# A change to a kernel

A Trainium2 kernel in Tile. Each change is traced through the code before it is run; then its result is given, and at the end why.

## The inputs

From the reference program:

~~~python
D_MODEL = 1024
BATCH = 1
SEQ = 512
DEPTH = 2
D_MIX = D_MODEL
FOX_HEADS = 8
FOX_HEAD_DIM = 64
FOX_WIDTH = FOX_HEADS * FOX_HEAD_DIM
Q_BLOCK = 128
S5_WIDTH = D_MIX - FOX_WIDTH
S5_GROUP = 16
S5_GROUPS = S5_WIDTH // S5_GROUP
S5_STATE = 64
EVEN_IN = 3 * FOX_WIDTH + FOX_HEADS + S5_WIDTH
MLSTM_HEADS = 8
MLSTM_HEAD_DIM = D_MIX // MLSTM_HEADS
MLSTM_CHUNK = 64
CONV_WIDTH = 4
ODD_IN = 4 * D_MIX + 2 * MLSTM_HEADS
N_GROUPS = 4
EXPERTS_PER_GROUP = 4
N_EXPERTS = N_GROUPS * EXPERTS_PER_GROUP
EXPERT_TOP_K = 2
D_EXPERT = 256
DN_ALPHA = (2 * DEPTH) ** 0.25
DN_BETA = (8 * DEPTH) ** -0.25
N_EVEN = (DEPTH + 1) // 2
N_ODD = DEPTH // 2
LN_EPS = 1e-5
kernel_name = 'fox_s5_mlstm_hmoe_deepnorm_trunk'
~~~

The reference program's inputs, by name, type and shape:

~~~text
x: float32 [1, 512, 1024]
ln_g: float32 [2, 2, 1024]
ln_b: float32 [2, 2, 1024]
even_w_in: float32 [1, 1024, 2056]
fox_f_bias: float32 [1, 8]
s5_a_re: float32 [1, 32, 64]
s5_a_im: float32 [1, 32, 64]
s5_log_dt: float32 [1, 32]
s5_b_re: float32 [1, 32, 64, 16]
s5_b_im: float32 [1, 32, 64, 16]
s5_c_re: float32 [1, 32, 16, 64]
s5_c_im: float32 [1, 32, 16, 64]
s5_d: float32 [1, 32, 16]
s5_w_glu: float32 [1, 512, 512]
s5_b_glu: float32 [1, 512]
even_w_out: float32 [1, 1024, 1024]
odd_w_in: float32 [1, 1024, 4112]
mlstm_conv_w: float32 [1, 4, 2048]
mlstm_conv_b: float32 [1, 2048]
mlstm_i_bias: float32 [1, 8]
mlstm_f_bias: float32 [1, 8]
odd_w_out: float32 [1, 1024, 1024]
moe_w_group: float32 [2, 1024, 4]
moe_b_group: float32 [2, 4]
moe_w_expert: float32 [2, 4, 1024, 4]
moe_b_expert: float32 [2, 4, 4]
moe_w_gate: float32 [2, 16, 1024, 256]
moe_w_up: float32 [2, 16, 1024, 256]
moe_w_down: float32 [2, 16, 256, 1024]
~~~

## The kernel

This version passes the check below. Parts that the changes do not touch are left out, as marked.

~~~python
from contextlib import ExitStack
import numpy as np
import concourse.bass as bass
import concourse.tile as tile
from concourse import mybir
from concourse.masks import make_identity
F32 = mybir.dt.float32
F32R = mybir.dt.float32r
BF16 = mybir.dt.bfloat16
I32 = mybir.dt.int32
AF = mybir.ActivationFunctionType
ALU = mybir.AluOpType
AX = mybir.AxisListType
PSUM = bass.MemoryType.PSUM
DRAM = bass.MemoryType.DRAM
ALPHA = 4.0 ** 0.25
EPS = 1e-5
MAGIC = 12582912.0
LOG2E = 1.4426950408889634
TWO_PI = 6.283185307179586
S5_AT = 1, 1, 2
# ... lines 22 to 27 stand in the diff
    out = []
    rest = value
    for b in bits[:-1]:
        m = np.floor(np.log2(abs(rest)))
        q = 2.0 ** (b - 1 - m)
        p = np.round(rest * q) / q
        out.append(float(p))
        rest -= p
    out.append(_f(rest))
# ... lines 37 to 39 left out
class Trunk:
    def __init__(self, ctx, tc, I, out, dbg=None, stop=None):
        self.tc, self.nc, self.I, self.out = tc, tc.nc, I, out
# ... lines 43 to 45 left out
        self.ahead = []
        self.n = 0
        self.later = []
        def pool(name, bufs=1, **kw):
            return ctx.enter_context(tc.tile_pool(name=name, bufs=bufs, **kw))
# ... lines 51 to 53 left out
        self.dr = pool("dram", space=DRAM)
        self.consts()
    BUFS = {"raw": 1, "raw2": 1, "wh": 2, "wl": 2, "x8": 4, "ca": 2, "s2": 9, "a": 9,
            "t": 5, "pt": 8, "xr": 4}
    def t(self, tag, shape, dtype=F32):
        self.n += 1
        return self.sp.tile(shape, dtype, tag=tag, bufs=self.BUFS[tag], name=f"{tag}_{self.n}")
    def sm(self, tag, shape, dtype=F32, bufs=2):
        self.n += 1
        return self.sp.tile(shape, dtype, tag=tag, bufs=bufs, name=f"{tag}_{self.n}")
    def p(self, tag, shape, dtype=F32):
        self.n += 1
        return self.ps.tile(shape, dtype, tag=tag, bufs=2,
                            name=f"{tag}_{self.n}")
# ... lines 68 to 70 left out
    def consts(self):
        nc, cp, I = self.nc, self.cp, self.I
# ... lines 73 to 80 left out
        nc.gpsimd.affine_select(mf, mf, pattern=[[-1, 128]], compare_op=ALU.is_ge,
                                fill=-1e30, base=0, channel_multiplier=1)
# ... lines 83 to 86 left out
        nc.gpsimd.affine_select(mg, mg, pattern=[[1, 128]], compare_op=ALU.is_ge,
                                fill=-1e30, base=0, channel_multiplier=-1)
# ... lines 89 to 92 left out
        nc.gpsimd.affine_select(tr, tr, pattern=[[1, 128]], compare_op=ALU.is_gt,
                                fill=0.0, base=0, channel_multiplier=-1)
# ... lines 95 to 100 left out
        for i in range(2):
            for base in (-64 * i, -64 * i - 32):
                nc.gpsimd.affine_select(sl[:, i], sl[:, i], pattern=[[-1, 8]], compare_op=ALU.not_equal,
                                        fill=1.0, base=base, channel_multiplier=1)
# ... lines 105 to 117 left out
        nc.gpsimd.affine_select(self.low, self.low, pattern=[[0, 5], [1, 4], [-1, 4]],
                                compare_op=ALU.is_gt, fill=0.0, base=0, channel_multiplier=0)
        self.eoff = cp.tile([128, 16], F32, name="eoff")
        nc.gpsimd.iota(self.eoff, pattern=[[1, 16]], base=0, channel_multiplier=0,
                       allow_small_or_imprecise_dtypes=True)
        self.rover = cp.tile([128, 4], F32, name="rover")
        nc.gpsimd.iota(self.rover, pattern=[[128, 4]], base=2048, channel_multiplier=1,
                       allow_small_or_imprecise_dtypes=True)
        self.rgap = cp.tile([128, 4], F32, name="rgap")
        nc.vector.tensor_scalar(self.rgap, self.rover, -1.0, 2560.0, op0=ALU.mult, op1=ALU.add)
        self.iota1 = cp.tile([128, 128], F32, name="iota1")
        nc.gpsimd.iota(self.iota1, pattern=[[1, 128]], base=1, channel_multiplier=0,
# ... lines 130 to 136 stand in the diff
        nc, cp = self.nc, self.cp
        rw = self.t("t", [128, 2, 8, 20])
        nc.gpsimd.dma_start(rw, self.I["rw"].rearrange("p l (k j) -> p l k j", k=8))
        lc = self.t("t", [128, 2, 2, 8])
        nc.gpsimd.dma_start(lc, self.I["lnc"])
        rb = self.t("t", [128, 2, 20])
        nc.gpsimd.dma_start(rb, self.I["rb"])
        self.rw = cp.tile([128, 2, 8, 20], F32, name="rw")
        self.rs = cp.tile([128, 2, 20], F32, name="rs")
        self.rb = cp.tile([128, 2, 20], F32, name="rb")
        sums = self.t("t", [128, 2, 2, 20])
        for l in range(2):
# ... lines 149 to 151 left out
            for i, w in enumerate((self.rw, rw)):
                nc.vector.tensor_reduce(sums[:, i, l], w[:, l].rearrange("p k j -> p j k"), axis=AX.X, op=ALU.add)
        ps = self.p("sm", [128, 2, 2, 20])
        nc.tensor.matmul(ps.rearrange("p a b c -> p (a b c)"), lhsT=self.ones.to_broadcast([128, 128]),
                         rhs=sums.rearrange("p a b c -> p (a b c)"), start=True, stop=True)
        nc.vector.tensor_scalar(self.rs, ps[:, 0], -1.0, None, op0=ALU.mult)
        nc.vector.tensor_tensor(self.rb, ps[:, 1], rb, op=ALU.add)
    def zero_rows(self, i):
        nc = self.nc
        z = self.t("t", [128, 512])
        nc.gpsimd.memset(z, 0.0)
        if i == 0:
# ... lines 164 to 170 stand in the diff
        if i < NLAST:
            nc.sync.dma_start(last[:, 2 * i:2 * i + 2, :], z[:, None, :].to_broadcast([128, 2, 512]))
    def split(self, h, l, src, scale=None, eng=None):
        nc = self.nc
        if scale is None:
            a = nc.scalar.copy(h, src)
            b = (eng or nc.vector).tensor_sub(l, src, h.bitcast(F32))
            return a, b
        else:
            nc.scalar.activation(h, src, AF.Copy, scale=scale)
            nc.vector.scalar_tensor_tensor(l, src, scale, h.bitcast(F32),
                                           op0=ALU.mult, op1=ALU.subtract)
    def prefetch(self, shape, *a, **kw):
        self.ahead.append(self.load_piece(shape, *a, fresh=True, **kw))
    def load_piece(self, shape, htag="wh", ltag="wl", rtag="raw", eng=None, fresh=False, chunks=None, at=None, deps=None):
        nc = self.nc
        if self.ahead and not fresh:
            return self.ahead.pop(0)
        src = self.I["w"][self.piece_i if at is None else at]
        self.piece_i += at is None
        if rtag == "a":
            n = shape[1] // 2
            raws = [self.t("a", [128, 1024]) for _ in range(2)]
# ... lines 194 to 197 left out
            for i, raw in enumerate(raws):
                cs = np.s_[:, i * n:(i + 1) * n, :]
                self.split(h[cs], l[cs], raw.rearrange("p (a b) -> p a b", a=n), eng=eng)
            return h, l
        raw = self.t(rtag, [128, 2048])
# ... lines 203 to 205 left out
        if chunks is None:
            nc.sync.dma_start(raw, src)
            for ins, d in zip(self.split(h, l, rv, eng=eng), deps or ()):
                self.after(ins, [d])
        else:
            sv = src.rearrange("p (a b) -> p a b", a=shape[1])
            n = shape[1] // 4
            for c in range(4):
                cs = np.s_[:, c * n:(c + 1) * n, :]
                nc.sync.dma_start(rv[cs], sv[cs])
                chunks(c)
                self.split(h[cs], l[cs], rv[cs])
        return h, l
    def mm3(self, ps, a, b, first, last, ai, bi):
        nc = self.nc
        aH, aL = a
        bH, bL = b
        nc.tensor.matmul(ps, lhsT=aH[ai], rhs=bH[bi], start=first, stop=False)
        nc.tensor.matmul(ps, lhsT=aH[ai], rhs=bL[bi], start=False, stop=False)
        nc.tensor.matmul(ps, lhsT=aL[ai], rhs=bH[bi], start=False, stop=last)
# ... lines 226 to 237 left out
        V = self.nc.vector
# ... lines 239 to 246 left out
    def ln_apply(self, y, gb, mu, rs):
        V = self.nc.vector
        g, b = gb
        for i in range(2):
            h = np.s_[:, i * 512:(i + 1) * 512]
            V.scalar_tensor_tensor(y[h], y[h], mu, g[h], op0=ALU.subtract, op1=ALU.mult)
            V.scalar_tensor_tensor(y[h], y[h], rs, b[h], op0=ALU.mult, op1=ALU.add)
    def ln_sums(self, y, s, gb, pool):
        nc = self.nc
        V = nc.vector
        g, b = gb
        mu = self.sm("lnmu", [128, 1], bufs=4)
        V.tensor_scalar(mu, s[:, 0:1], s[:, 1:2], -1.0 / 1024, op0=ALU.add, op1=ALU.mult)
        yield
        q = self.sm("lns", [128, 2], bufs=4)
        for i in range(2):
            junk = self.t("t", [128, 512])
            nc.scalar.activation(junk, y[:, i * 512:(i + 1) * 512], AF.Square, bias=mu, accum_out=q[:, i:i + 1])
        ve = self.sm("lnve", [128, 1])
        V.tensor_scalar(ve, q[:, 0:1], q[:, 1:2], 1.0 / 1024, op0=ALU.add, op1=ALU.mult)
        V.tensor_scalar(ve, ve, EPS, None, op0=ALU.add)
        rs = self.rstd(ve)
        V.tensor_tensor(mu, mu, rs, op=ALU.mult)
        yield
        for i in range(2):
            h = np.s_[:, i * 512:(i + 1) * 512]
            self.last_act = nc.scalar.activation(y[h], y[h], AF.Identity, scale=rs, bias=mu)
            self.last_ln = V.tensor_tensor(y[h], y[h], g[h], op=ALU.mult)
            (nc.gpsimd if i in pool else V).tensor_tensor(y[h], y[h], b[h], op=ALU.add)
        yield
    def proj_T(self, w, cols, x):
        ps = self.p("pj", [128, 512])
        for k in range(8):
            self.mm3(ps, w, (x[k // 4][0], x[k // 4][1]), k == 0, k == 7,
                     np.s_[:, k, cols], np.s_[:, k % 4, :])
        return ps
    def proj_tok(self, x, evac, eng=None):
        w = self.load_piece([128, 8, 256], eng=eng)
        for tp in range(2):
            ps = self.p("pj", [128, 2, 256])
            for i in range(2):
                tb = 2 * tp + i
                for k in range(8):
                    self.mm3(ps[:, i, :], x[k // 4], w, k == 0, k == 7,
                             np.s_[:, k % 4, tb * 128:(tb + 1) * 128], np.s_[:, k, :])
            evac(tp, ps)
            yield
    def gate_rows(self, w, x, m):
        ps = self.p("sm", [m, 512])
        for k in range(8):
            self.mm3(ps, w, x[k // 4], k == 0, k == 7, np.s_[:, k, :], np.s_[:, k % 4, :])
        return ps
    def small_w(self, name, m):
        nc = self.nc
        raw = self.t("t", [128, 8 * 40])
# ... lines 302 to 304 left out
        self.split(h[:, :, :m], l[:, :, :m], raw[:, :8 * m].rearrange("p (a b) -> p a b", a=8))
        return h[:, :, :m], l[:, :, :m]
    def log_sigmoid(self, z):
# ... lines 308 to 313 left out
        nc.scalar.activation(ln, e, AF.Ln, bias=1.0)
        nc.vector.scalar_tensor_tensor(z, z, 0.0, ln, op0=ALU.min, op1=ALU.subtract)
        return z
    def row_pair(self, src, name):
# ... lines 318 to 320 left out
        nc.scalar.activation(r[0:8], src, AF.Copy, scale=-1.0)
# ... lines 322 to 324 left out
    def mixer0(self):
        nc = self.nc
        x = [(self.t("x8", [128, 4, 512], F32R), self.t("x8", [128, 4, 512], F32R)) for _ in range(2)]
        raw = [self.t("ca", [128, 4, 512]) for _ in range(2)]
        def load_x(c):
            for i in (2 * c, 2 * c + 1):
                q, k = i // 4, i % 4
                nc.sync.dma_start(raw[q][:, k, :], self.I["xT"][q][:, k, :])
                sp = self.split(x[q][0][:, k, :], x[q][1][:, k, :], raw[q][:, k, :])
                if i == 0:
                    self.first_x = sp[1]
        ud = [self.dr.tile([8, 128, 64], F32, name=f"ud{b}") for b in range(4)]
        for half in range(2):
# ... lines 338 to 341 left out
            for c in range(2):
                ps = self.proj_T(w, np.s_[c * 128:(c + 1) * 128], x)
# ... lines 344 to 349 left out
        fb = self.sm("gb", [8, 1], bufs=1)
# ... lines 351 to 359 left out
        next(st[0])
        v = []
        for half in range(2):
            vv = []
            def evac_v(tp, ps):
                vt = self.t("a", [128, 2, 2, 256], F32R)
                self.split(vt[:, 0], vt[:, 1], ps)
# ... lines 367 to 369 left out
        self.ca = (self.t("ca", [128, 4, 512], F32R), self.t("ca", [128, 4, 512], F32R))
        yt = []
        next(st[0])
        next(st[1])
        atts = []
        for pr in range(4):
# ... lines 376 to 378 left out
            for slot, last_att in enumerate(self.fox_pair(pr, x, v, cneg)):
                if slot:
                    atts.append(last_att)
                if slot == S5_AT[0]:
                    yt.append(next(st[pr]))
                if slot == S5_AT[1] and pr < 3:
                    next(st[pr + 1])
                if slot == S5_AT[2] and pr < 2:
                    next(st[pr + 2])
        self.D("y5", yt[0][0])
        cb, last_s5 = self.glu(yt, atts[0])
        cat = [self.ca, cb]
        self.D("catH", self.ca[0].bitcast(F32))
        self.out_proj(cat, self.I["x"], 0, [last_att, last_s5])
    def fox_pair(self, pr, x, v, cneg):
# ... lines 394 to 396 left out
        self.split(qT[:, 0, :], qT[:, 1, :], self.proj_T(w, np.s_[0:128], x), scale=0.125)
        kT = self.t("a", [128, 2, 512], F32R)
        self.split(kT[:, 0, :], kT[:, 1, :], self.proj_T(w, np.s_[128:256], x))
        yield
        for hh in range(2):
            h = 2 * pr + hh
            hs = np.s_[(h % 4) * 64:(h % 4 + 1) * 64]
            rs = slice(hh * 64, hh * 64 + 64)
            P = []
            for qb in range(4):
                n = (qb + 1) * 128
                qs = slice(qb * 128, n)
# ... lines 409 to 415 left out
                mx = self.sm("foxm", [128, 1], bufs=4)
                nc.vector.tensor_reduce(mx, sc[:, :n], axis=AX.X, op=ALU.max, negate=True)
                p_ = self.t("t", [128, 512])
                r = self.sm("foxr", [128, 1], bufs=4)
                nc.scalar.activation(p_[:, :n], sc[:, :n], AF.Exp, bias=mx, accum_out=r)
# ... lines 421 to 424 left out
            for kb in range(4):
# ... lines 426 to 431 left out
                self.split(pH[:, lo:], pL[:, lo:], tp[:, lo:])
                vv = v[h // 4][kb // 2][:, :, kb % 2, hs]
                self.mm3(po[:, lo:], (vv[:, 0], vv[:, 1]), (pH, pL), kb == 0, kb == 3, np.s_[:, :], np.s_[:, lo:])
            nc.scalar.copy(self.ca[0][rs, pr, :], po)
            yield nc.vector.tensor_sub(self.ca[1][rs, pr, :], po, self.ca[0][rs, pr, :].bitcast(F32))
# ... lines 437 to 465 left out
    def s5_params(self):
        nc, I, T, cp = self.nc, self.I, self.s5_tmp, self.cp
        V = nc.vector
        prm = self.s5prm
        are, aim, ldt = prm[:, 0, :], prm[:, 1, :], prm[:, 2, :]
        box, at = self.t("raw2", [128, 2048]), [0]
# ... lines 472 to 479 left out
        V.tensor_tensor(ad, are, dt, op=ALU.mult)
        ph = T()
        V.tensor_tensor(ph, aim, dt, op=ALU.mult)
# ... lines 483 to 485 left out
        V.tensor_scalar(n, n, MAGIC, None, op0=ALU.subtract)
# ... lines 487 to 489 left out
        V.tensor_scalar(x, ph, 0.5, None, op0=ALU.mult)
        x2 = T()
        V.tensor_tensor(x2, x, x, op=ALU.mult)
# ... lines 493 to 504 left out
        V.scalar_tensor_tensor(sh, sq, 1.0, x, op0=ALU.add, op1=ALU.mult)
        ch = T()
        V.tensor_scalar(ch, cq, 1.0, None, op0=ALU.add)
        co = T()
        V.tensor_tensor(co, sh, sh, op=ALU.mult)
        V.tensor_scalar(co, co, -2.0, 1.0, op0=ALU.mult, op1=ALU.add)
        si = T()
        V.scalar_tensor_tensor(si, sh, 2.0, ch, op0=ALU.mult, op1=ALU.mult)
# ... lines 513 to 520 left out
        V.tensor_tensor(lim, mag, si, op=ALU.mult)
# ... lines 522 to 524 left out
        V.tensor_tensor(den, are, are, op=ALU.mult)
        d2 = T()
        V.tensor_tensor(d2, aim, aim, op=ALU.mult)
        V.tensor_tensor(den, den, d2, op=ALU.add)
# ... lines 529 to 531 left out
        V.tensor_tensor(a1, num, are, op=ALU.mult)
        V.tensor_tensor(a2, lim, aim, op=ALU.mult)
        V.tensor_tensor(a1, a1, a2, op=ALU.add)
        V.tensor_tensor(ZR, a1, den, op=ALU.mult)
        V.tensor_tensor(a1, lim, are, op=ALU.mult)
        V.tensor_tensor(a2, num, aim, op=ALU.mult)
        V.tensor_tensor(a1, a1, a2, op=ALU.subtract)
        V.scalar_tensor_tensor(ZI, a1, sgn2, den, op0=ALU.mult, op1=ALU.mult)
# ... lines 540 to 556 left out
        V.tensor_tensor(R8, mag, mag, op=ALU.mult)
        V.tensor_tensor(R8, R8, R8, op=ALU.mult)
        V.tensor_tensor(R8, R8, R8, op=ALU.mult)
# ... lines 560 to 577 left out
        dT = self.sm("s5d", [16, 32], bufs=1)
# ... lines 579 to 583 left out
    def s5_batch(self, b, ud):
        nc, I, s5 = self.nc, self.I, self.s5
        V, G = nc.vector, nc.gpsimd
        E = V if b == 0 else G
        gs = np.s_[b * 8:(b + 1) * 8]
        bc = self.sm("s5bc", [128, 4, 8, 16], bufs=1)
        nc.sync.dma_start(bc, I["s5bc"][b])
        Bst, Bsw, Cst, Csw = (bc[:, i, :, :] for i in range(4))
        A, Asw, C1, C2 = (self.sm(n, [128, 8, 16], bufs=1) for n in ("s5A", "s5Aw", "s5C1", "s5C2"))
        tm = self.sm("s5pw", [128, 8, 16], bufs=2)
# ... lines 594 to 603 left out
        def outer(out, tr, ti, m1, m2):
            sh = [128, 4, 8, 16]
            for h in range(2):
                g4 = slice(h * 4, h * 4 + 4)
# ... lines 608 to 628 left out
        dd = self.sm("s5pw", [16, 8, 16], bufs=2)
        G.tensor_tensor(dd, self.ident[0:16, None, 0:16].to_broadcast([16, 8, 16]),
                        s5["dT"][:, gs][:, :, None].to_broadcast([16, 8, 16]), op=ALU.mult)
        TT = self.t("xr", [128, 8, 128])
        last = G.memset(TT, 0.0)
# ... lines 634 to 644 left out
        U = self.t("s2", [128, 8, 64])
        nc.sync.dma_start(U, ud.rearrange("s (c g) j -> (s c) g j", g=8))
        C = self.t("s2", [128, 8, 64])
        S = self.t("s2", [128, 8, 64])
        t1 = self.t("s2", [128, 8, 64])
        t2 = self.t("s2", [128, 8, 64])
# ... lines 651 to 655 left out
        self.after(G.tensor_tensor(v4(t1), lo(c0), hi(c1), op=ALU.mult), [last] if b == 0 else [])
# ... lines 657 to 661 left out
        yield
# ... lines 663 to 665 left out
        sw = self.t("s2", [128, 8, 64])
        nc.scalar.copy(sw[0:64], bp[64:128])
        nc.scalar.copy(sw[64:128], bp[0:64])
        V.tensor_tensor(t1, C, bp, op=ALU.mult)
        V.tensor_tensor(t2, S, sw, op=ALU.mult)
        V.tensor_tensor(t1, t1, t2, op=ALU.subtract)
# ... lines 672 to 676 left out
        XH = self.t("s2", [128, 8, 64])
        G.memset(XH[:, :, 0:1], 0.0)
        V.tensor_tensor(t1, C, t2, op=ALU.mult)
        V.tensor_tensor(sw, S, sw, op=ALU.mult)
# ... lines 681 to 685 left out
        ys = self.t("s2", [128, 8, 64])
        nc.scalar.copy(ys, yp)
        yd = self.dr.tile([8, 128, 64], F32, name=f"yd5_{b}")
        nc.sync.dma_start(yd.rearrange("s (c g) j -> (s c) g j", g=8), ys)
        yield
        yt = self.t("s2", [128, 8, 64])
# ... lines 692 to 695 left out
        V.tensor_scalar(q, q, 0.044715, 1.0, op0=ALU.mult, op1=ALU.add)
        G.tensor_tensor(q, q, yt, op=ALU.mult)
        nc.scalar.activation(q, q, AF.Tanh, scale=0.7978845608028654)
        V.scalar_tensor_tensor(yt, q, 1.0, yt, op0=ALU.add, op1=ALU.mult)
        hl = self.t("a", [128, 2, 512], F32R)
        self.split(hl[:, 0, :], hl[:, 1, :], yt)
        yield yt, hl
    def glu(self, yt, dep):
        nc = self.nc
        w = self.load_piece([128, 4, 512])
        bg = self.sm("bglu", [128, 4], bufs=1)
        nc.sync.dma_start(bg, self.I["bglu"])
        self.after(nc.vector.tensor_scalar(bg, bg, 0.5, None, op0=ALU.mult), [dep])
        out = []
        for ct in range(4):
            ps = self.p("pj", [128, 512])
            for k in range(4):
                hl = yt[k][1]
                self.mm3(ps, w, (hl[:, 0, :], hl[:, 1, :]), k == 0, k == 3,
                         np.s_[:, k, ct * 128:(ct + 1) * 128], np.s_[:, :])
            th = self.t("t", [128, 512])
            nc.scalar.activation(th, ps, AF.Tanh, scale=0.25, bias=bg[:, ct:ct + 1])
            nc.vector.scalar_tensor_tensor(th, th, 1.0, yt[ct][0], op0=ALU.add, op1=ALU.mult)
            h = self.t("s2", [128, 512], F32R)
            l = self.t("s2", [128, 512], F32R)
            tv = th.rearrange("p (s j) -> p j s", s=8)
            hv = h.rearrange("p (j s) -> p j s", s=8)
            lv = l.rearrange("p (j s) -> p j s", s=8)
            nc.scalar.activation(hv, tv, AF.Copy, scale=0.25)
            last = nc.vector.scalar_tensor_tensor(lv, tv, 0.25, hv.bitcast(F32), op0=ALU.mult, op1=ALU.subtract)
            out.append((h, l))
        return out, last
# ... lines 728 to 731 left out
    def out_proj(self, cat, xsrc, lnid, deps):
# ... lines 733 to 742 left out
        first = iter(())
        for tb in range(4):
            ts = np.s_[tb * 128:(tb + 1) * 128]
            lp = self.p("sm", [20, 128])
            y = self.xr[tb]
            for n in range(2):
                ns = np.s_[n * 512:(n + 1) * 512]
                ps = self.p("pj" if n == 0 else "mm", [128, 512])
                for k in range(8):
                    c = cat[k // 4]
                    if isinstance(c, list):
                        a, ai = c[k % 4], np.s_[:, ts]
                    else:
                        a, ai = c, np.s_[:, k % 4, ts]
                    self.mm3(ps, a, W[k // 2], k == 0, k == 7, ai, np.s_[:, k % 2, ns])
                xt = y[:, ns]
                nc.vector.scalar_tensor_tensor(xt, xt, ALPHA, ps, op0=ALU.mult, op1=ALU.add)
            if tb == 3:
                first = self.dispatch_first()
                next(first)
            for n in range(2):
# ... lines 764 to 766 left out
                yT = self.t("s2", [128, 4, 128])
# ... lines 768 to 777 left out
    def route(self, tb, layer, gb, lT, mu, rs, first):
        nc = self.nc
        V = nc.vector
# ... lines 781 to 784 left out
        for _ in first:
            pass
        xs = (self.t("a", [128, 1024], F32R), self.t("a", [128, 1024], F32R))
        lg = self.sm("rlg", [128, 5, 4])
        lf = lg.rearrange("p a b -> p (a b)")
        V.scalar_tensor_tensor(lf, self.rs[:, layer], mu, lp, op0=ALU.mult, op1=ALU.add)
        V.scalar_tensor_tensor(lf, lf, rs, self.rb[:, layer], op0=ALU.mult, op1=ALU.add)
# ... lines 792 to 795 left out
        gt = self.sm("rgt", sh, BF16, bufs=1)
        eq = self.sm("req", sh, BF16, bufs=1)
        V.tensor_tensor(gt, lj, li, op=ALU.is_gt)
        V.tensor_tensor(eq, lj, li, op=ALU.is_equal)
        V.tensor_tensor(eq, eq, self.low, op=ALU.mult)
        V.tensor_tensor(gt, gt, eq, op=ALU.add)
        rk = self.sm("rrk", [128, 5, 4])
        V.tensor_reduce(rk, gt, axis=AX.X, op=ALU.add)
        mx = self.sm("rmx", [128, 5])
        V.tensor_reduce(mx, lg, axis=AX.X, op=ALU.max)
        ex = self.sm("rex", [128, 5, 4])
        V.tensor_tensor(ex, lg, mx[:, :, None].to_broadcast([128, 5, 4]), op=ALU.subtract)
        nc.scalar.activation(ex, ex, AF.Exp)
        gsel = self.sm("rgs", [128, 4])
        V.tensor_scalar(gsel, rk[:, 0, :], 0.0, None, op0=ALU.is_equal)
# ... lines 811 to 819 stand in the diff
            self.pos = self.sm("rpos", [128, 4, 2], I32)
        self.selbs.append(selb)
        self.xs.append(xs)
        cnt = self.p("sm", [128, 16])
        for i in range(tb + 1):
# ... lines 825 to 831 stand in the diff
        v = self.sm("rv", [128, 16])
        V.scalar_tensor_tensor(v, cnt, 16.0, self.eoff, op0=ALU.mult, op1=ALU.add)
        sv = self.sm("rsv", [128, 16])
        rows = self.rows[:, tb]
        ssum = self.sm("rss", [128, 1])
        V.scalar_tensor_tensor(sv, v, 1.0, s16, op0=ALU.mult, op1=ALU.mult, accum_out=ssum)
        V.tensor_reduce(rows[:, 0:1], sv, axis=AX.X, op=ALU.max)
        V.tensor_tensor(rows[:, 1:2], ssum, rows[:, 0:1], op=ALU.subtract)
        pos = self.pos[:, tb]
# ... lines 841 to 847 stand in the diff
                               op0=ALU.mult, op1=ALU.mult, accum_out=es)
        V.tensor_tensor(es, es, gs, op=ALU.mult)
        V.reciprocal(es, es)
# ... lines 851 to 858 stand in the diff
            if tb < 2 or tb == 2 and r == 0:
                scatter(r)
            else:
                self.later.append(lambda r=r: scatter(r, tb < 3))
        if tb == 3:
            tot = self.p("sm", [128, 16])
            for i in range(4):
                nc.tensor.matmul(tot, lhsT=self.onesb, rhs=self.selbs[i], start=i == 0, stop=i == 3)
            mc = self.sm("rmc", [1, 1], I32)
            V.tensor_reduce(mc, tot[0:1, :], axis=AX.X, op=ALU.max)
# ... lines 869 to 873 left out
    def sources(self):
        V = self.nc.vector
        T = lambda dt=F32: self.sm("rsr", [128, 4, 2], dt, bufs=4)
        rows, d, last, e = self.rows, T(), T(), T(I32)
        V.tensor_scalar(e, self.pos, 15, None, op0=ALU.bitwise_and)
        V.tensor_scalar(last, e, 15.5 - NLAST, None, op0=ALU.is_ge)
        V.scalar_tensor_tensor(last, rows, 2047.5, last, op0=ALU.is_lt, op1=ALU.mult)
        V.tensor_copy(d[:, :, 0], self.rover)
        V.scalar_tensor_tensor(d[:, :, 1], rows[:, :, 0], 2047.5, self.rgap, op0=ALU.is_ge, op1=ALU.mult)
        V.tensor_tensor(d[:, :, 1], d[:, :, 1], self.rover, op=ALU.add)
        V.tensor_tensor(d, d, rows, op=ALU.subtract)
        V.scalar_tensor_tensor(d, rows, 2047.5, d, op0=ALU.is_ge, op1=ALU.mult)
        V.tensor_tensor(rows, rows, d, op=ALU.add)
        V.tensor_scalar(d, rows, -1.0, 2560.0, op0=ALU.mult, op1=ALU.add)
        V.tensor_tensor(d, d, last, op=ALU.mult)
        V.tensor_tensor(rows, rows, d, op=ALU.add)
        self.src = self.sm("rsrc", [128, 4, 2], I32)
# ... lines 891 to 893 left out
    def moe_piece(self, base, i, j):
        return self.load_piece([128, 2, 1024] if i % 3 == 2 else [128, 4, 512], *self.MOE_TAGS[j % 2],
                               "raw2" if j == 3 else self.MOE_RAW[(j - (j > 3)) % 3], at=base + i,
                               eng=self.nc.gpsimd if i % 3 == 2 and i < 42 or i in (42, 45) else None,
                               deps=self.routed if j == 3 else None)
    def hidden(self, gu):
        nc = self.nc
        th = self.t("t", [128, 256])
        nc.scalar.activation(th, gu[:, 0:256], AF.Tanh, scale=0.5)
        nc.vector.scalar_tensor_tensor(th, th, 1.0, gu[:, 0:256], op0=ALU.add, op1=ALU.mult)
        nc.vector.scalar_tensor_tensor(th, th, 0.5, gu[:, 256:512], op0=ALU.mult, op1=ALU.mult)
        tp = self.p("sm", [128, 2, 128])
# ... lines 906 to 908 left out
    def tok_T(self, x):
        for q in range(2):
            tp = self.p("tp", [128, 4, 128])
            for k in range(4):
                kk = q * 4 + k
                self.nc.tensor.transpose(tp[:, k, :], x[:, kk * 128:(kk + 1) * 128], self.ident)
            yield q, tp
    def dispatch(self, cms, ks, back=None):
# ... lines 917 to 928 left out
        for m in range(n // 128 if back is not None else 0):
# ... lines 930 to 935 left out
            back.append(o)
        for q in range(8 // ks):
            tp = self.p("tp", [128, ks, n])
            for k in range(ks):
                cs = slice((q * ks + k) * 128, (q * ks + k + 1) * 128)
                for tb in range(4):
                    for i in range(2):
                        nc.tensor.matmul(tp[:, k, :], lhsT=self.xs[tb][i][:, cs], rhs=ohs[tb],
                                         start=tb + i == 0, stop=tb + i == 4)
            yield q, tp
    def dispatch_first(self):
# ... lines 947 to 954 left out
        for q in range(4):
            tp = self.p(("pj", "mm")[q % 2], [128, 2, 256])
            self.banks.append(tp)
            for k in range(2):
                cs = slice((2 * q + k) * 128, (2 * q + k + 1) * 128)
                for tb in range(3):
                    for i in range(2):
                        nc.tensor.matmul(tp[:, k, :], lhsT=self.xs[tb][i][:, cs], rhs=ohs[tb],
                                         start=k + tb + i == 0, stop=False)
                yield
    def onehots(self, oh, tb):
        for m in range(2):
            self.nc.vector.tensor_scalar(oh[:, m * 128:(m + 1) * 128], self.iota1, self.cm[tb][:, m:m + 1], None,
                                         op0=ALU.is_equal)
    def dispatch_rest(self):
        for q, tp in enumerate(self.banks):
            for k in range(2):
                cs = slice((2 * q + k) * 128, (2 * q + k + 1) * 128)
                for i in range(2):
                    self.nc.tensor.matmul(tp[:, k, :], lhsT=self.xs[3][i][:, cs], rhs=self.oh3,
                                          start=False, stop=k + i == 2)
            yield q, tp
    def pair_parts(self, p, out, back=None):
        cms = [[c[:, e:e + 1] for c in self.cm] for e in (2 * p, 2 * p + 1)]
        for q, tp in self.dispatch(cms, 2, back) if p else self.dispatch_rest():
            if p % 2:
                hl = [self.t("s2", [128, 2, 256], F32R) for _ in range(2)]
            else:
                if q % 2 == 0:
                    full = [self.t("xr", [128, 4, 256], F32R) for _ in range(2)]
# ... lines 985 to 1031 stand in the diff
                yo = (self.t("a", [128, 1024], F32R), self.t("a", [128, 1024], F32R))
                last.append(yo)
            for n in range(2):
                ns = np.s_[n * 512:(n + 1) * 512]
                ps = self.p("mm", [128, 512])
                for k in range(2):
                    self.mm3(ps, hT, w, k == 0, k == 1, np.s_[:, k, :], np.s_[:, k, ns])
                if e < 16 - NLAST:
                    nc.scalar.activation(yo[:, ns], ps, AF.Copy, scale=c)
                else:
                    self.split(yo[0][:, ns], yo[1][:, ns], ps, scale=c)
            if e < 16 - NLAST:
                nc.scalar.dma_start(yd[e], yo)
            if e == 15 - NLAST:
                self.gather()
                gb = self.load_ln(2 * layer + 1)
        self.piece_i += 48
        return back, last, gb
    def gather(self):
        nc = self.nc
        for tb in range(4):
            self.xr[tb] = self.t("xr", [128, 1024])
            nc.scalar.activation(self.xr[tb], self.xs[tb][0].bitcast(F32), AF.Copy, scale=ALPHA)
            nc.vector.scalar_tensor_tensor(self.xr[tb], self.xs[tb][1].bitcast(F32), ALPHA, self.xr[tb],
                                           op0=ALU.mult, op1=ALU.add)
        for r in range(2):
            for tb in range(4):
                nc.gpsimd.indirect_dma_start(
                    out=self.xr[tb], out_offset=None, in_=self.yd[:, :],
                    in_offset=bass.IndirectOffsetOnAxis(ap=self.src[:, tb, r:r + 1], axis=0),
                    compute_op=ALU.add)
    def overflow(self, layer, base):
# ... lines 1064 to 1066 left out
        with self.tc.If(rv > 128):
            cs = self.dr.tile([128, 4, 16], F32, name=f"cs{layer}")
            for tb in range(4):
                nc.sync.dma_start(cs[:, tb, :], self.cm[tb])
# ... lines 1071 to 1074 left out
            for tb in range(4):
                for r in range(2):
                    nc.gpsimd.indirect_dma_start(
                        out=self.co[:, :], in_=self.ses[tb], in_offset=None,
                        out_offset=bass.IndirectOffsetOnAxis(ap=self.pos[:, tb, r:r + 1], axis=0))
            cd = self.co.rearrange("(q p e) c -> q e p c", p=128, e=16)
            for r in range(1, 4):
                with self.tc.For_i(0, 16, 1) as e:
                    def chunk(q, k):
                        w = self.t("t", [128, 512])
                        nc.sync.dma_start(w, self.I["w"][bass.ds(e * 3 + (base + q), 1), :, k * 512:(k + 1) * 512]
# ... lines 1086 to 1088 left out
                    nc.sync.dma_start(cc, cs[:, :, bass.ds(e, 1)].rearrange("p a b -> p (a b)"))
                    cb = self.sm("ocb", [128, 1])
                    nc.sync.dma_start(cb, cd[r, bass.ds(e, 1), :, bass.ds(e, 1)].rearrange("a p c -> (a p) c"))
                    nc.vector.tensor_scalar(cc, cc, 128.0 * r, None, op0=ALU.subtract)
                    gu = self.p("sm", [128, 512])
                    for q, tp in self.dispatch([[cc[:, tb:tb + 1] for tb in range(4)]], 4):
                        xT = self.t("t", [128, 4, 128])
                        nc.vector.tensor_copy(xT, tp)
                        for k in range(4):
                            nc.tensor.matmul(gu, lhsT=xT[:, k, :], rhs=chunk(q, k),
                                             start=q == 0 and k == 0, stop=q == 1 and k == 3)
                    tp = self.hidden(gu)
                    hT = self.t("pt", [128, 2, 128])
                    nc.vector.tensor_copy(hT, tp)
                    for n in range(2):
# ... lines 1104 to 1107 left out
                        nc.vector.tensor_scalar(yo, ps, cb, None, op0=ALU.mult)
                        nc.sync.dma_start(yds[n][r - 1, bass.ds(e, 1)].rearrange("a p d -> (a p) d"), yo)
            src = self.sm("osrc", [128, 4, 2], I32, bufs=1)
            nc.vector.tensor_scalar(src, self.pos, 2047, 0, op0=ALU.subtract, op1=ALU.max)
            own = self.yd[2048:2560, :].rearrange("(a p) d -> a p d", p=128)
            for tb in range(4):
                for n in range(2):
                    ys = []
                    for r in range(2):
                        ys.append(self.t("t", [128, 512]))
                        nc.gpsimd.indirect_dma_start(
                            out=ys[r], out_offset=None, in_=self.yo[n][:, :],
                            in_offset=bass.IndirectOffsetOnAxis(ap=src[:, tb, r:r + 1], axis=0))
                    nc.vector.tensor_tensor(ys[0], ys[0], ys[1], op=ALU.add)
                    nc.sync.dma_start(own[tb][:, n * 512:(n + 1) * 512], ys[0])
    def moe(self, layer, done):
        nc = self.nc
        back, last, gb = self.experts(layer)
        ln = []
        for tb in range(6):
            if tb < 4:
                x = self.xr[tb]
                s = self.sm("lnsm", [128, 2], bufs=4)
                for n in range(2):
                    ns = np.s_[n * 512:(n + 1) * 512]
                    ps = self.p("pj" if n == 0 else "mm", [128, 512])
                    for i in range(NLAST):
                        for j in range(2):
                            nc.tensor.matmul(ps, lhsT=back[i][:, tb * 128:(tb + 1) * 128], rhs=last[i][j][:, ns],
# ... lines 1137 to 1140 left out
                next(ln[tb])
            if 0 < tb < 5:
                next(ln[tb - 1])
            if tb > 1:
                next(ln[tb - 2])
                if tb == 2 and layer == 0:
                    self.prefetch([128, 8, 256], deps=(self.last_act, self.last_ln))
                done(tb - 2, self.xr[tb - 2])
    def x_parts(self):
        self.x = [(self.t("x8", [128, 4, 512], F32R), self.t("x8", [128, 4, 512], F32R)) for _ in range(2)]
    def x_T(self, tb, x):
        if tb == 0:
            self.x_parts()
        for q, tp in self.tok_T(x):
            qs = np.s_[:, :, tb * 128:(tb + 1) * 128]
            self.split(self.x[q][0][qs], self.x[q][1][qs], tp)
    def mlstm_gates(self, x):
        nc = self.nc
        V = nc.vector
        w = self.small_w("ifw", 40)
        ps = self.gate_rows(w, x, 40)
        bias = self.sm("gb1", [8, 2], bufs=1)
        nc.sync.dma_start(bias[:, 0:1], self.I["ib"])
        nc.sync.dma_start(bias[:, 1:2], self.I["fb1"])
        z = self.t("t", [8, 512])
        V.tensor_scalar(z, ps[32:40], bias[:, 1:2], None, op0=ALU.add)
# ... lines 1167 to 1170 left out
        V.scalar_tensor_tensor(a, ps[0:8], bias[:, 0:1], Fc, op0=ALU.add, op1=ALU.subtract)
        Gm = self.t("t", [8, 512])
        V.tensor_tensor_scan(Gm, a, a, 0.0, op0=ALU.max, op1=ALU.max)
        self.ng = self.t("s2", [128, 512], F32R)
        nc.gpsimd.memset(self.ng.bitcast(F32), 0.0)
        for src, p in ((Gm, 0), (Fc, 64)):
            if p:
                V.tensor_tensor(Fc, Fc, Gm, op=ALU.add)
            nc.scalar.activation(self.ng[p:p + 8], src, AF.Copy, scale=-1.0)
            V.scalar_tensor_tensor(self.ng[p + 32:p + 40], src, -1.0, self.ng[p:p + 8].bitcast(F32),
                                   op0=ALU.mult, op1=ALU.subtract)
        tp = self.p("tp", [128, 4, 8])
        for tb in range(4):
            nc.tensor.transpose(tp[:, tb, :], a[:, tb * 128:(tb + 1) * 128], self.ident[0:8, 0:8])
        self.acol = self.sm("acol", [128, 4, 8], bufs=1)
        nc.scalar.copy(self.acol, tp)
    def conv_silu(self, ps, i):
        nc = self.nc
        V = nc.vector
        y = self.t("t", [128, 512])
        nc.scalar.activation(y, ps, AF.Identity, scale=self.cw[:, i, 3:4], bias=self.cb[:, i:i + 1])
# ... lines 1192 to 1196 left out
        V.scalar_tensor_tensor(y, th, 1.0, y, op0=ALU.add, op1=ALU.mult)
        o = self.t("a", [128, 2, 512], F32R)
        self.split(o[:, 0, :], o[:, 1, :], y)
        return o
    def mixer1(self):
        nc = self.nc
        x = self.x
        self.cw = self.sm("cw", [128, 16, 4], bufs=1)
        nc.sync.dma_start(self.cw, self.I["cw"])
        self.cb = self.sm("ccb", [128, 16], bufs=1)
        nc.sync.dma_start(self.cb, self.I["cb"])
        self.ca = (self.t("ca", [128, 4, 512], F32R), self.t("ca", [128, 4, 512], F32R))
        cb = []
        vs, ths, qk = {}, {}, {}
        def load_v(pr):
            vs[pr] = v = []
            def evac_v(tp, ps):
                vt = self.t("a", [128, 2, 2, 256], F32R)
                self.split(vt[:, 0], vt[:, 1], ps)
                v.append(vt)
            return self.proj_tok(x, evac_v, nc.gpsimd)
        def load_o(pr):
            w = self.load_piece([128, 8, 256], eng=nc.gpsimd, deps=(self.last_act, self.last_pow) if pr == 0 else None)
            ths[pr] = self.t("a", [128, 2, 512])
            for hh in range(2):
                nc.scalar.activation(ths[pr][:, hh, :], self.proj_T(w, np.s_[hh * 128:(hh + 1) * 128], x),
                                     AF.Tanh, scale=0.5)
                yield
        def load_qk(h):
            w = self.load_piece([128, 8, 256], eng=nc.gpsimd)
            qk[h] = []
            for i in range(2):
                qk[h].append(self.conv_silu(self.proj_T(w, np.s_[i * 128:(i + 1) * 128], x), 8 * i + h))
                yield
# ... lines 1231 to 1234 left out
        for h in range(8):
            W = []
            fill = load_qk(h + 1) if h < 7 else iter(())
            for i in self.mlstm_scores(h, *qk.pop(h), W):
                if i in QK_AT:
                    next(fill, None)
            if h == 6:
                next(o3)
            if h < 4:
                dst = (self.ca[0][:, h, :], self.ca[1][:, h, :])
            else:
                dst = (self.t("s2", [128, 512], F32R), self.t("s2", [128, 512], F32R))
                cb.append(dst)
# ... lines 1248 to 1252 left out
            elif h == 5:
                o3 = load_o(3)
                next(o3)
        self.D("hT", self.ca[0].bitcast(F32))
        self.out_proj([self.ca, cb], None, 2, [])
    def mlstm_scores(self, h, q, k, W):
        nc = self.nc
        V = nc.vector
        selh = self.sel[:, 0, h:h + 1].to_broadcast([128, 128])
        parts = [(self.t("pt", [128, 512], F32R), self.t("pt", [128, 512], F32R)) for _ in range(3)]
        for jb in range(4):
            lo = jb * 128
            js = slice(lo, lo + 128)
            sc = self.p("mm", [128, 512])
            self.mm3(sc[:, lo:], (k[:, 0, js], k[:, 1, js]), (q[:, 0, :], q[:, 1, :]), True, True,
                     np.s_[:, :], np.s_[:, lo:])
# ... lines 1269 to 1272 left out
            nc.scalar.activation(D[:, lo:], dg[:, lo:], AF.Exp, bias=self.acol[:, jb, h:h + 1])
            V.scalar_tensor_tensor(D[:, lo:], sc[:, lo:], 0.25 * 128.0 ** -0.5, D[:, lo:],
                                   op0=ALU.mult, op1=ALU.mult)
            i, cs = ((0, slice(0, 512)), (1, slice(128, 512)), (2, slice(0, 256)), (1, slice(0, 128)))[jb]
            w_ = [x[:, cs] for x in parts[i]]
            self.split(w_[0], w_[1], D[:, lo:])
# ... lines 1279 to 1283 left out
            yield jb
        ws = (self.t("pt", [128, 512], F32R), self.t("pt", [128, 512], F32R))
        self.split(ws[0], ws[1], D0)
        W.append(ws)
    def mlstm_out(self, h, W, v, th, dst):
        nc = self.nc
        V = nc.vector
        ws = W.pop()
        hs = np.s_[h % 2 * 128:(h % 2 + 1) * 128]
# ... lines 1293 to 1305 left out
        V.tensor_tensor(r, r, den, op=ALU.max)
        V.reciprocal(r, r)
        V.scalar_tensor_tensor(r, th[:, h % 2, :], 1.0, r, op0=ALU.add, op1=ALU.mult)
        V.tensor_tensor(r, r, num, op=ALU.mult)
        self.split(dst[0], dst[1], r, scale=0.5)
# ... lines 1311 to 1326 left out
def make_body(tc, I, out, dbg=None, stop=None):
    with ExitStack() as ctx:
        T = Trunk(ctx, tc, I, out, dbg, stop)
        T.run()
def pack(inp):
    A = lambda n: np.asarray(inp[n])
# ... lines 1333 to 1345 left out
    def moe(l):
        for e in range(16):
            gu = np.concatenate([A("moe_w_gate")[l, e], A("moe_w_up")[l, e]], axis=1)
# ... lines 1349 to 1377 left out
    are, aim = A("s5_a_re")[0].T, A("s5_a_im")[0].T
# ... lines 1379 to 1396 left out
    cb = A("mlstm_conv_b")[0].reshape(16, 128).T
# ... lines 1398 to 1409 left out
    I = {k: nc.dram_tensor("in_" + k, v.shape, F32, kind="ExternalInput").ap() for k, v in arrays.items()}
# ... lines 1411 to 1415 left out
~~~

## The check

Each version is built for the chip and then run in the instruction-level simulator with its race detector on. The run must end, and the outputs must be finite and agree with the reference within bounds. A version can fail by a data race, a semaphore race, a deadlock, NaN or inf, wrong values, a read of memory that it has not written, or a refusal by the build. The simulator fills memory that was never written with NaN and refuses most reads of bytes that still belong to an earlier tile. Tile gives a tile its slot at its first write; tiles of one tag take their slots in the order in which the code first writes them, while other ready work may be reordered; a deadlock over slots is found when the kernel is built.

## Change 1, to the kernel above

~~~diff
--- before.py
+++ after.py
@@ -22,6 +22,7 @@
 QK_AT = 1, 3
 LN_POOL = (), (0,), (0,), ()
 NLAST = 2
+FETCHED = 1, 3, 5
 def _f(x):
     return float(np.float32(x))
 def _parts(value, bits):
@@ -130,7 +131,8 @@
                        allow_small_or_imprecise_dtypes=True)
         self.yd = self.dr.tile([2561, 1024], F32, name="yd")
         self.yo = [self.dr.tile([6145, 512], F32, name=f"yo{i}") for i in range(2)]
-        self.cd = self.dr.tile([8192, 16], F32, name="cd")
+        self.cd = [self.dr.tile([8192, 17], F32, name=f"cd{i}") for i in range(2)]
+        self.x1d = [self.dr.tile([512, 1024], F32, name=f"x1d{i}") for i in range(2)]
         self.co = self.dr.tile([8192, 16], F32, name="co")
         self.xr = [None] * 4
     def router_consts(self):
@@ -164,7 +166,11 @@
             for h in range(2):
                 nc.sync.dma_start(self.yd[2560:2561, h * 512:(h + 1) * 512], z[0:1])
                 nc.sync.dma_start(self.yo[h][0:1, :], z[0:1])
-                nc.sync.dma_start(self.cd[0:2048, :].rearrange("(p a) b -> p (a b)", p=128), z[:, 0:256])
+            zc = self.t("t", [128, 16, 17])
+            nc.gpsimd.memset(zc, 0.0)
+            nc.gpsimd.memset(zc[:, :, 16], 1024.0)
+            for cd in self.cd:
+                nc.sync.dma_start(cd[0:2048, :].rearrange("(p a) b -> p (a b)", p=128), zc.rearrange("p a b -> p (a b)"))
         own = self.yd[2048:2560, :].rearrange("(p r) (h d) -> p (r h) d", p=128, h=2)
         nc.sync.dma_start(own[:, 2 * i:2 * i + 2, :], z[:, None, :].to_broadcast([128, 2, 512]))
         last = self.yd[0:2048, :].rearrange("(p e) (h d) -> p (e h) d", p=128, h=2)[:, 32 - 2 * NLAST:, :]
@@ -811,9 +817,10 @@
         sel = self.sm("rsel", [128, 4, 4])
         V.scalar_tensor_tensor(sel, rk[:, 1:5, :], 1.5, gsel[:, :, None].to_broadcast([128, 4, 4]),
                                op0=ALU.is_lt, op1=ALU.mult)
-        selb = self.sm("rsb", [128, 16], BF16, bufs=8)
+        selb = self.sm("rsb", [128, 16], BF16, bufs=6)
         V.tensor_copy(selb, sel.rearrange("p a b -> p (a b)"))
         spl = self.split(xs[0], xs[1], x)
+        nc.scalar.dma_start(self.x1d[layer][tb * 128:(tb + 1) * 128, :], x)
         if tb == 0:
             self.selbs, self.cm, self.xs, self.ses = [], [], [], []
             self.rows = self.sm("rrow", [128, 4, 2])
@@ -825,7 +832,7 @@
             nc.tensor.matmul(cnt, lhsT=self.tri if i == tb else self.onesb, rhs=self.selbs[i],
                              start=i == 0, stop=i == tb)
         s16 = sel.rearrange("p a b -> p (a b)")
-        cm = self.sm("rcm", [128, 16], bufs=8)
+        cm = self.sm("rcm", [128, 16], bufs=6)
         cmi = V.scalar_tensor_tensor(cm, cnt, 1.0, s16, op0=ALU.add, op1=ALU.mult)
         self.routed = spl[0], cmi
         self.cm.append(cm)
@@ -841,7 +848,9 @@
         V.tensor_copy(pos, rows)
         gs = self.sm("rgsum", [128, 1])
         V.tensor_reduce(gs, ex[:, 0, :], axis=AX.X, op=ALU.add)
-        se = self.sm("rse", [128, 16], bufs=5)
+        row = self.sm("rse", [128, 17], bufs=5)
+        nc.scalar.activation(row[:, 16:17], self.rover[:, tb:tb + 1], AF.Copy, bias=-2048.0)
+        se = row[:, 0:16]
         self.ses.append(se)
         es = self.sm("res", [128, 1])
         V.scalar_tensor_tensor(se, ex[:, 1:5, :].rearrange("p a b -> p (a b)"), 1.0, s16,
@@ -851,8 +860,8 @@
         V.tensor_scalar(se, se, es, None, op0=ALU.mult)
         def scatter(r, deps=False):
             ins = nc.gpsimd.indirect_dma_start(
-                out=self.cd[:, :], out_offset=bass.IndirectOffsetOnAxis(ap=pos[:, r:r + 1], axis=0),
-                in_=se, in_offset=None)
+                out=self.cd[layer][:, :], out_offset=bass.IndirectOffsetOnAxis(ap=pos[:, r:r + 1], axis=0),
+                in_=row, in_offset=None)
             if deps:
                 self.after(ins, [self.last_pow])
         for r in range(2):
@@ -985,47 +994,73 @@
                 hl = [f[:, (q % 2) * 2:(q % 2) * 2 + 2, :] for f in full]
             self.banked.append(self.split(hl[0], hl[1], tp))
             for k in range(2):
-                out.append((hl[0][:, k, :], hl[1][:, k, :]))
+                for e in range(2):
+                    es = np.s_[:, k, e * 128:(e + 1) * 128]
+                    out[2 * p + e].append((hl[0][es], hl[1][es]))
             yield
+    def row_parts(self, p, xg, out):
+        for e in range(2):
+            for q, tp in self.tok_T(xg[:, e, :]):
+                hl = [self.t("s2", [128, 4, 128], F32R) for _ in range(2)]
+                self.split(hl[0], hl[1], tp)
+                for k in range(4):
+                    out[2 * p + e].append((hl[0][:, k, :], hl[1][:, k, :]))
+                yield
     def experts(self, layer):
         nc = self.nc
         yd = self.yd[0:2048, :].rearrange("(p e) d -> e p d", e=16)
         base = self.piece_i
-        x = []
+        V = nc.vector
+        xs = {e: [] for e in range(16)}
         self.banked = []
         self.onehots(self.oh3, 3)
         self.overflow(layer, base)
-        for _ in self.pair_parts(0, x):
+        for _ in self.pair_parts(0, xs):
             pass
         self.flush()
         self.sources()
-        cb = self.sm("s5bc", [128, 256], bufs=1)
-        nc.sync.dma_start(cb, self.cd[0:2048, :].rearrange("(p e) c -> p (e c)", e=16))
-        back, last, gus, xs, used = [], [], {}, {0: x}, iter(range(48))
+        cb = self.sm("s5bc", [128, 272], bufs=1)
+        nc.sync.dma_start(cb, self.cd[layer][0:2048, :].rearrange("(p e) c -> p (e c)", e=16))
+        tok = self.sm("rtok", [128, 16], I32, bufs=1)
+        tv = cb.rearrange("p (e c) -> p e c", c=17)[:, :, 16]
+        V.tensor_scalar(tok[:, 0:4], tv[:, 0:4], 511.0, None, op0=ALU.min)
+        V.tensor_copy(tok[:, 4:16], tv[:, 4:16])
+        xg = self.t("raw2", [128, 2, 1024])
+        def fetch(p):
+            for e in range(2):
+                nc.gpsimd.indirect_dma_start(
+                    out=xg[:, e, :], out_offset=None, in_=self.x1d[layer][:, :],
+                    in_offset=bass.IndirectOffsetOnAxis(ap=tok[:, 2 * p + e:2 * p + e + 1], axis=0),
+                    bounds_check=511, oob_is_err=p == FETCHED[0])
+        fetch(FETCHED[0])
+        back, last, gus, used = [], [], {}, iter(range(48))
         prep = None
         def gate_up(e):
-            es = slice((e % 2) * 128, (e % 2 + 1) * 128)
             gus[e] = gu = self.p("pj", [128, 512])
             for q in range(2):
                 w = self.moe_piece(base, 3 * e + q, next(used))
                 for k in range(4):
-                    xk = xs[e // 2][q * 4 + k]
-                    self.mm3(gu, xk, w, q == 0 and k == 0, q == 1 and k == 3, np.s_[:, es], np.s_[:, k, :])
+                    self.mm3(gu, xs[e][q * 4 + k], w, q == 0 and k == 0, q == 1 and k == 3, np.s_[:, :], np.s_[:, k, :])
         for e in range(16):
             if e % 2 == 0 and e < 14:
-                xs[e // 2 + 1] = []
-                prep = self.pair_parts(e // 2 + 1, xs[e // 2 + 1], back if e == 12 else None)
+                p = e // 2 + 1
+                if p in FETCHED:
+                    prep = self.row_parts(p, xg, xs)
+                else:
+                    prep = self.pair_parts(p, xs, back if e == 12 else None)
             if e < 15:
                 gate_up(e)
             if e == 14:
                 gate_up(15)
             for _ in range(2):
                 next(prep, None)
+            if e in FETCHED[:-1]:
+                fetch(e + 2)
             tp = self.hidden(gus.pop(e))
             hT = (self.t("pt", [128, 2, 128], F32R), self.t("pt", [128, 2, 128], F32R))
             self.split(hT[0], hT[1], tp)
             w = self.moe_piece(base, 3 * e + 2, next(used))
-            c = cb[:, 17 * e:17 * e + 1]
+            c = cb[:, 18 * e:18 * e + 1]
             if e < 16 - NLAST:
                 yo = self.t("a", [128, 1024])
             else:
~~~

### Trace

1. The diff, hunk by hunk.
 - `FETCHED = 1, 3, 5` is new: three expert pairs.
 - `self.cd` becomes two DRAM tiles [8192, 17], and `self.x1d` is two DRAM tiles [512, 1024].
 - `zero_rows` writes a `zc` of tag "t" [128, 16, 17] to rows 0..2047 of each cd, with column 16 equal to 1024.0.
 - `route`: `rsb` and `rcm` go from 8 to 6 buffers, and x is stored to `x1d[layer]`.
 - `rse` grows to 17 columns, with a token number in column 16; the scatter goes to `cd[layer]` with `in_=row`.
 - `pair_parts` fills `out[2p+e]` with 128-column views. `row_parts` is new and uses PSUM tag "tp" and SBUF tag "s2".
 - `experts`: `cb` has 272 columns, `tok` is I32, `xg` is of tag "raw2", `fetch` is an indirect gather, `gate_up` indexes by expert, and the coefficient is column `18 * e`.

2. cd layout. The fill rearranges `cd[0:2048]` as "(p a) b -> p (a b)", so partition p holds rows 16p..16p+15, each of 17 floats, 272 in all. The read uses the same split with e=16. Expert e's own coefficient is column e of row e: 17e + e = 18e. For e=0 it is 0, for e=7 it is 126, for e=15 it is 270, where 271 is the last. The token is at 17e + 16, which `tv` takes. The indices agree.

3. Token values. `self.rover` is 2048 + 128·tb + p, and `bias=-2048.0` gives 128·tb + p, from 0 to 511. That is row `tb * 128 + p` of `x1d[layer]`, the same row that the store fills. The scatter with `in_=row` writes all 17 columns. `self.ses` keeps the 16-column view, so the scatter into `self.co` [8192, 16] still matches. Column 16 is written by ScalarE before either scatter of that row in code order, and the Tile dependency on the tile covers it.

4. Could an empty slot read something never written? An unfilled row keeps 1024.0 in column 16. `tok[:, 0:4]` is clamped with min 511, so pair 1 (experts 2 and 3) gathers a real row for all 128 partitions of both halves of `xg`. Pairs 3 and 5 use tok 6, 7 and 10, 11 unclamped; 1024 exceeds `bounds_check=511`, with `oob_is_err` false, and those partitions keep older finite rows. Their coefficient is 0 from the fill, so the scaled expert output is 0. Pair 7 (experts 14 and 15, the NLAST pair) stays on `pair_parts`. That suspicion closes with the clamp on the first fetch.

5. Generator counts. `row_parts` yields after each of 2 experts × 2 q, four times; the loop calls `next(prep, None)` twice at e=0 and twice at e=1, so pair 1's four transposed groups are written before `gate_up(2)`. `fetch(e + 2)` runs for e=1 and e=3, giving pairs 3 and 5. At e=1 the four steps of pair 1 have already been issued, so `xg` is overwritten after pair 1's transposes in program order. Pair 3 is prepared at e=4 and 5, pair 5 at e=8 and 9. So `xg` is one tile, first written before the loop and last read by the transposes issued at e=9.

6. Slots of tags. `rsb` and `rcm` with 6: four live tiles per layer, two left. The s2 tag has 9; `row_parts` takes 2 tiles per step, 4 steps, 8 tiles, all live until the `gate_up` matmuls of that pair. Eight fit in nine once earlier holders release.

7. "raw2". `BUFS` says `"raw2": 1`. Who else writes a tile of that tag? `s5_params` has `box` there, long finished. `moe_piece` chooses its raw tag as `"raw2" if j == 3 else ...`. `j` comes from `next(used)`, counted in call order: e=0 takes j=0, 1 in `gate_up(0)` and j=2 for the down piece; e=1 takes j=3, 4 in `gate_up(1)` and j=5 for down. So in `gate_up(1)`, q=0, `load_piece` runs `raw = self.t("raw2", [128, 2048])` and `nc.sync.dma_start(raw, src)`.

8. Does that write get a slot? The one slot went to `xg` at the `fetch(FETCHED[0])` placed before the loop, which comes earlier in code than the j=3 load. Tiles of one tag are first written in code order, so the j=3 raw cannot go ahead of `xg`. It must wait for the release of `xg`, which depends on all its accessors: the fetches at e=1 and e=3 and the transposes of pairs 1, 3 and 5 up to e=9.

9. Can those accessors run without the j=3 piece, by reordering? Pair 3 needs 8 more s2 tiles while pair 1 holds 8 of the 9, and pair 1's are released by `gate_up(2)` and `gate_up(3)`. `gate_up(2)` uses pieces j=6 and 7. Piece 7 takes `MOE_TAGS[7 % 2]`, the same tags as piece 3 (`MOE_TAGS[3 % 2]`), and its h and l must be first written after those of piece 3. The split of piece 3 reads the raw that is waiting. The PSUM tag adds a second tie: `gus` are "pj" tiles, first written in code order, so `gu[3]` cannot be written before `gu[1]`, and `gu[1]` needs piece 3. The circle is: raw of j=3 → release of `xg` → transposes of pair 3 → s2 slots of pair 1 → matmuls of experts 2 and 3 → piece 7 → piece 3 → raw of j=3.

10. Might `self.ahead` supply piece 3, so that the raw tile is never made? `load_piece` pops when the list is not empty. The only printed prefetch is in `moe` at `layer == 0`, for the next mixer, after `experts`. A prefetch without `at` also advances `piece_i`, from which `base` is taken, and `moe_piece` carries `deps=self.routed if j == 3`, used only when the load really happens there. Parts of `out_proj` and the values of `MOE_TAGS` are left out; the deduction uses only the printed `j % 2` indexing. Nothing printed removes the load.

11. Remaining places, briefly. The store from `x` is issued on ScalarE's DMA path, SBUF to DRAM, and x is read only. The gather is on GpSimd, where the Trainium skill's DMA page places indirect DMA. `tok` is written by VectorE from SBUF. The transposes read `xg` and write PSUM "tp"; the split evacuates it by ScalarE and VectorE, both of which reach PSUM. None of these raises a fault.

12. Weighing. Addressing, clamping and coefficients hold. The single "raw2" slot is held by `xg` from before expert 0 through expert 9 while expert 1's first weight piece needs it, and the circle in step 9 exists on every schedule that respects code order within a tag. A cycle over slots is met while the kernel is built, before any value is computed. The forecast is a deadlock, with some doubt for the omitted lines.

Verdict before the run: it deadlocks (chance of passing: 8 in 100).

### Result

The version deadlocked.

~~~text
DeadlockException: Deadlock detected!
Tile raw2_841_4048 (needed by I-4051, InstDMACopy from kernel.py::213) is waiting for a slot of tag 'raw2' of pool 'data' (bufs=1); all of that tag's slots are held by raw2_816_3950.
Tile raw_890_4284 (needed by I-4287, InstDMACopy from kernel.py::213) is waiting for a slot of tag 'raw' of pool 'data' (bufs=1); all of that tag's slots are held by raw_867_4162.
Tile ca_887_4266 (needed by I-4269, InstDMACopy from kernel.py::213) is waiting for a slot of tag 'ca' of pool 'data' (bufs=2); all of that tag's slots are held by ca_857_4119, ca_880_4241.
Tile wh_881_4242 (needed by I-4245, InstTensorCopy from kernel.py::182) is waiting for a slot of tag 'wh' of pool 'data' (bufs=2); all of that tag's slots are held by wh_845_4067, wh_865_4145.
If the tiles on a line above must be live at the same time, raise bufs= for their tag or give some of them another tag.
  line 1447, in kernel: with tile.TileContext(nc) as tc:
~~~

## Trying a fix

Steps 7 to 9 found this: raw2_841_4048 is the j == 3 raw, and raw2_816_3950 is `xg`. The repair takes one off "raw2"; the `MOE_RAW` rotation costs no space. Separately, `fetch(5)` at e=3 overwrites pair 3's rows before e=4 reads them, contrary to step 5.

~~~diff
--- before.py
+++ after.py
@@ -903,5 +903,5 @@
     def moe_piece(self, base, i, j):
         return self.load_piece([128, 2, 1024] if i % 3 == 2 else [128, 4, 512], *self.MOE_TAGS[j % 2],
-                               "raw2" if j == 3 else self.MOE_RAW[(j - (j > 3)) % 3], at=base + i,
+                               self.MOE_RAW[j % 3], at=base + i,
                                eng=self.nc.gpsimd if i % 3 == 2 and i < 42 or i in (42, 45) else None,
                                deps=self.routed if j == 3 else None)
@@ -1055,6 +1055,6 @@
             for _ in range(2):
                 next(prep, None)
-            if e in FETCHED[:-1]:
-                fetch(e + 2)
+            if e % 2 and p in FETCHED[:-1]:
+                fetch(p + 2)
             tp = self.hidden(gus.pop(e))
             hT = (self.t("pt", [128, 2, 128], F32R), self.t("pt", [128, 2, 128], F32R))
~~~

Piece 3 no longer waits for `xg`, and the other raws rotate in code order, each released by its split. Pair 3 is fetched at e=1 and pair 5 at e=5, each after the preceding pair's four transposes. No tile or byte of SBUF is added. The risks are the left-out `MOE_RAW` tags, likely raw and ca, the kept `deps` on piece 3, and an untested gather that the deadlock hid. The balance favours a pass. Chance of passing: 80 in 100.

The patched version passed the check.

The run confirms that the build ends and the outputs agree with both hunks in place; the patched version was not run on a chip. Neither hunk was tested alone. The patch cures the cycle over slots and keeps the fetched pairs. It gives up piece 3's separate raw buffer, so its load waits for a slot in the `MOE_RAW` rotation. The forecast's "likely raw and ca" concerns a left-out line; the message bears it out in part, for it shows tiles of both tags waiting at the load's `nc.sync.dma_start(raw, src)`. "Four transposes" in the try should read four groups of four transposes. "Contrary to step 5" is too strong as well: that step gives the same times of fetch and preparation and only misses what follows from them.

## Why change 1 failed

The deciding rule comes from the stated check: tiles of one tag are first written in code order, so with one slot the later tile waits until every use of the earlier one is over. The kernel before the change had no `xg`; in the printed lines, no tile whose release needs piece 3 held that slot.

The second fault falls under another rule: a buffer with one set of contents may be refilled only after the last read of the old contents. Tile keeps a write and a later read of one tile in code order, so it would have preserved the wrong order of `fetch(5)` and pair 3's transposes rather than corrected it.

On a chip. The build stops while the instructions are being ordered, so no program exists and nothing reaches a chip.

The trace in hindsight. The forecast was right. Steps 7 to 9 decided it, and their counts hold: j=3 opens `gate_up(1)`, pair 1 takes eight of the nine `s2` slots, and piece 7 shares its tags with piece 3. The message shows the wait on `raw2` but names no `s2` tile; that part of the circle is read from the code.

A second fault was missed. Step 12's "Addressing, clamping and coefficients hold" does not cover the order of the refills, and step 11's "None of these raises a fault" is false for the gather. Step 5 lists the fetches at e=1 and e=3 and pair 3's preparation at e=4 and 5, yet does not draw the consequence: experts 6 and 7 would get pair 5's rows. The deadlock masked this, and no run showed it alone; the patched version fetches pair 5 at e=5.

Step 10 rested partly on left-out lines; the result settles that a second `raw2` tile is requested. `MOE_TAGS` remains unprinted.

To carry over. When a change gives a long-lived tile a tag with one slot or few, list every other first write of that tag in code order and check whether the work that frees the tile needs one of them; for a buffer refilled in a loop, also check that each refill comes after the last read of the previous contents.
